# A change to a kernel

A Trainium2 kernel in raw Bass. Each change is traced through the code before it is run; then its result is given, and at the end why.

## The inputs

From the reference program:

~~~python
D_MODEL = 1024
BATCH = 1
SEQ = 1024
DEPTH = 1
SB_HEADS = 16
SB_HEAD_DIM = 64
SB_WIDTH = SB_HEADS * SB_HEAD_DIM
SB_BLOCK = 128
GLA_HEADS = 4
GLA_KEY_WIDTH = D_MODEL // 2
GLA_VALUE_WIDTH = D_MODEL
GLA_DK = GLA_KEY_WIDTH // GLA_HEADS
GLA_DV = GLA_VALUE_WIDTH // GLA_HEADS
GLA_GATE_RANK = 16
GLA_GATE_TAU = 16.0
GLA_CHUNK = 64
D_FF = -(-8 * D_MODEL // (3 * 256)) * 256
RMS_EPS = 1e-6
IN_SIZES = (SB_WIDTH, SB_WIDTH, SB_WIDTH,
            GLA_KEY_WIDTH, GLA_KEY_WIDTH, GLA_VALUE_WIDTH, GLA_VALUE_WIDTH, GLA_GATE_RANK,
            D_MODEL, D_MODEL)
IN_WIDTH = sum(IN_SIZES)
kernel_name = "hybrid_stickbreak_gla_gated_block"
_drawn_inputs = setup_inputs
def setup_inputs(seed: int = 0) -> dict:
    key = jax.random.key(seed)
    ks = jax.random.split(key, 16)
    f32 = jnp.float32
    nrm = lambda k, shape, fan_in: jax.random.normal(k, shape, f32) * (fan_in ** -0.5)
    gain = lambda k, shape: 1.0 + 0.02 * jax.random.normal(k, shape, f32)
    return {
        "x": jax.random.normal(ks[0], (BATCH, SEQ, D_MODEL), f32),
        "norm1_g": gain(ks[1], (DEPTH, D_MODEL)),
        "w_in": nrm(ks[2], (DEPTH, D_MODEL, IN_WIDTH), D_MODEL),
        "sb_q_norm_g": gain(ks[3], (DEPTH, SB_HEAD_DIM)),
        "sb_k_norm_g": gain(ks[4], (DEPTH, SB_HEAD_DIM)),
        "gla_gate_w2": nrm(ks[5], (DEPTH, GLA_GATE_RANK, GLA_KEY_WIDTH), GLA_GATE_RANK),
        "gla_gate_b": 0.1 * jax.random.normal(ks[6], (DEPTH, GLA_KEY_WIDTH), f32),
        "gla_out_norm_g": gain(ks[7], (DEPTH, GLA_DV)),
        "w_branch_sb": nrm(ks[8], (DEPTH, SB_WIDTH, D_MODEL), SB_WIDTH),
        "w_branch_gla": nrm(ks[9], (DEPTH, GLA_VALUE_WIDTH, D_MODEL), GLA_VALUE_WIDTH),
        "w_out": nrm(ks[10], (DEPTH, D_MODEL, D_MODEL), D_MODEL),
        "norm2_g": gain(ks[11], (DEPTH, D_MODEL)),
        "w_ffn_gate": nrm(ks[12], (DEPTH, D_MODEL, D_FF), D_MODEL),
        "w_ffn_up": nrm(ks[13], (DEPTH, D_MODEL, D_FF), D_MODEL),
        "w_ffn_down": nrm(ks[14], (DEPTH, D_FF, D_MODEL), D_FF),
    }
def setup_inputs(seed=0):
    import zlib
    import numpy as np
    out = dict(_drawn_inputs(seed))
    spreads = {}
    factors = {'norm1_g': 3.243,
     'sb_q_norm_g': 22.578,
     'sb_k_norm_g': 29.11,
     'gla_gate_b': 3.792,
     'gla_out_norm_g': 8.0,
     'norm2_g': 11.349}
    for name, (base, spread) in spreads.items():
        noise = np.random.default_rng([zlib.crc32(name.encode()), seed]).standard_normal(out[name].shape)
        drawn = base * np.exp(spread * noise) if base else spread * noise
        out[name] = __import__('jax').numpy.asarray(drawn.astype(out[name].dtype))
    for name, factor in factors.items():
        out[name] = (out[name] * factor).astype(out[name].dtype)
    return out
~~~

## The kernel

This version passes the check below. Parts that the changes do not touch are left out, as marked.

~~~python
from contextlib import ExitStack
import numpy as np
import concourse.bass as bass
from concourse import mybir
F32 = mybir.dt.float32
F32R = mybir.dt.float32r
I32 = mybir.dt.int32
BF16 = mybir.dt.bfloat16
ALU = mybir.AluOpType
ACT = mybir.ActivationFunctionType
AX_X = mybir.AxisListType.X
ds = bass.ds
P = 128
S = 1024
D = 1024
KT = D // P
TT = S // P
# ... lines 18 to 22 left out
GLA_HEADS, GLA_DK, GLA_DV = 4, 128, 256
# ... lines 24 to 29 left out
GLQ, GLK, GLV, GLR, GLLR = 3072, 3584, 4096, 5120, 6144
# ... lines 31 to 48 left out
class Weights:
# ... lines 50 to 72 left out
    def split(self, pool, lot, step, done=None):
# ... lines 74 to 81 left out
        for at in (slice(0, D // 2), slice(D // 2, D)):
            ins = self.nc.gpsimd.tensor_tensor(lo[:, at], raw[:, at], hi[:, at], ALU.subtract)
# ... lines 84 to 108 left out
def make_constants(nc, pool, c, made):
    chain = Chain(pool, made)
# ... lines 111 to 157 left out
def stick_breaking(nc, c, hT, w_in, qk_gains, osb_t, gates_t, W, following, ot, ot_out, ot_read, ogla_t, z0, y, y_in):
    with ExitStack() as ctx:
# ... lines 160 to 184 left out
        G = [ps(f"g{h}", [P, HALF]) for h in range(NH)]
# ... lines 186 to 229 left out
        with nc.Block() as block:
# ... lines 231 to 312 left out
            def _(pe):
# ... lines 314 to 399 left out
                def branch_tile(it, k):
# ... lines 401 to 405 left out
                    for half in range(NH):
                        at = slice(half * HALF, (half + 1) * HALF)
                        for n, (wp, xp) in enumerate(((0, 0), (0, 1), (1, 0))):
# ... lines 409 to 544 left out
            def _(dve):
# ... lines 546 to 557 left out
                def low_q(prep, half):
                    dve.wait_ge(q_high, NH * prep + half + 1)
                    at = slice(half * HALF, (half + 1) * HALF)
                    nc.vector.tensor_tensor(q_st[:, 1, at], G[half][:], q_st[:, 0, at], ALU.subtract
# ... lines 562 to 591 left out
                def low_k(prep, half):
                    dve.wait_ge(k_high, NH * prep + half + 1)
                    at = slice(half * HALF, (half + 1) * HALF)
                    nc.vector.tensor_tensor(k_st[:, 1, at], k_new[:, at], k_st[:, 0, at], ALU.subtract
# ... lines 596 to 608 left out
                def differ(prep, half, use):
                    dve.wait_ge(vt_copied, 1 + 2 * prep + half + 1)
                    at = slice(half * HALF, (half + 1) * HALF)
                    nc.vector.tensor_tensor(steps[:, at], vt[:, at], G[half][:], ALU.subtract
                                            ).then_inc(g_free[half], 1)
                def low_v(prep, part):
                    dve.wait_ge(v_high, 2 * prep + part + 1)
                    at = [v[:, 4 * part:4 * part + 4, :, x, :] for x in range(2)]
                    nc.vector.tensor_tensor(at[1], v_block(part), at[0], ALU.subtract).then_inc(v_ready, 1)
# ... lines 618 to 645 left out
                def wt_low(it, m, last):
# ... lines 647 to 649 left out
                    nc.vector.tensor_tensor(wt_lo[:, m % 2, a:HALF], weight_bank(m, last)[:, a:HALF], wt_hi[:, m % 2, a:HALF],
                                            ALU.subtract).then_inc(lo_ready, 1)
                def branch_low(i):
                    dve.wait_ge(og_high, i + 1)
                    nc.vector.tensor_tensor(hT[1][:, i, :], og[:, i % BRANCH_RING, :], hT[0][:, i, :], ALU.subtract
# ... lines 655 to 706 left out
def norm_and_linear_attention(nc, c, hT, x, x_ssq, x_gain, w_in, w2, gate_b, out_gain, ogla_t, gates_t, W, first_tiles,
# ... lines 708 to 712 left out
    with ExitStack() as ctx:
# ... lines 714 to 726 left out
        with ExitStack() as place:
            rows = place.enter_context(nc.sbuf_tensor("norm1_rows", [P, TT, D], F32))
# ... lines 729 to 748 left out
        G = [ps(f"g{h}", [P, HALF]) for h in range(NH)]
# ... lines 750 to 762 left out
        made = sem("made")
# ... lines 764 to 794 left out
        with nc.Block() as block:
            @block.sync
            def _(sp):
# ... lines 798 to 812 left out
                cols = [(GLQ, GLA_DK), (GLK, GLA_DK), (GLV, GLA_DV), (GLV + P, GLA_DV), (GLR, GLA_DV), (GLR + P, GLA_DV)]
                for n, (col, _) in enumerate(cols):
                    if n >= 2:
                        W.load(sp, 0, n, weight_cols(w_in, col))
                def body(it, last):
                    for n, (col, width) in enumerate(cols):
# ... lines 819 to 833 left out
            def _(pool):
# ... lines 835 to 841 left out
                chain = Chain(pool, made)
# ... lines 843 to 867 left out
            def _(pe):
# ... lines 869 to 905 left out
                def first_half_tile(half):
# ... lines 907 to 910 left out
                    for n, (a, b) in enumerate(((w_hi, x_hi), (w_hi, x_lo), (w_lo, x_hi))):
# ... lines 912 to 921 left out
                def low_rank(half):
# ... lines 923 to 926 left out
                    for n, (part, k) in enumerate(steps):
# ... lines 928 to 1006 left out
            def _(act):
# ... lines 1008 to 1053 left out
                def high(n):
                    half, k = n // KT, n % KT
                    act.wait_ge(turned, n + 1)
                    nc.scalar.activation(h_hi[:, k, half * HALF:(half + 1) * HALF], turn[n % len(turn)], ACT.Copy,
                                         scale=x_g[:, k:k + 1]).then_inc(h_high, 1)
# ... lines 1059 to 1062 left out
                for n in range(GROUPS):
                    high(n)
# ... lines 1065 to 1149 left out
            def _(dve):
# ... lines 1151 to 1167 left out
                def low(n):
                    half, k = n // KT, n % KT
                    at = slice(half * HALF, (half + 1) * HALF)
                    dve.wait_ge(h_high, n + 1)
                    if n == 0:
                        dve.wait_ge(x_gain_ready, 1)
                    nc.vector.scalar_tensor_tensor(h_lo[:, k, at], turn[n % len(turn)], x_g[:, k:k + 1], h_hi[:, k, at],
                                                   ALU.mult, ALU.subtract).then_inc(h_split, 1)
# ... lines 1176 to 1181 left out
                for n in range(GROUPS):
                    low(n)
# ... lines 1184 to 1187 left out
                nc.vector.tensor_tensor(lr_both[:, :, LR_LOW:LR_COLS], lr_raw[:], lr_both[:, :, 0:LR], ALU.subtract
# ... lines 1189 to 1191 left out
                nc.vector.tensor_tensor(w2_st[64:P, :], w2_raw[64:P, :], w2_st[64:P, :], ALU.subtract).then_inc(w2_split, 1)
                dve.wait_ge(w2_split, 2)
                def stack_low_rank(half):
# ... lines 1195 to 1199 left out
                    for row in (LR_LOW, 64 + LR_LOW):
                        nc.vector.tensor_tensor(lr_st[row:row + LR, at], lr_t[:, at], lr_st[0:LR, at], ALU.subtract
# ... lines 1202 to 1209 left out
                def cumulate(prep, use):
# ... lines 1211 to 1218 left out
                    chain.link(nc.vector.tensor_tensor(e1, e1, e0, ALU.subtract))
# ... lines 1220 to 1226 left out
                def next_decay(prep, use):
# ... lines 1228 to 1230 left out
                    chain.link(nc.vector.tensor_tensor(decay[:, 1, :], decay[:, 1, :], decay[:, 0, :], ALU.subtract))
                def next_scan(prep):
                    nc.vector.tensor_tensor_scan(C[:], keep[:], decay[:, 1, :], 0.0, ALU.mult, ALU.add).then_inc(d_ready, 1)
                def exponents(prep, task):
# ... lines 1235 to 1237 left out
                    if task == 1:
                        view = lambda t: t.rearrange("p (c t) -> p c t", t=P)
                        nc.vector.tensor_tensor(view(e), view(C[:])[:, :, P - 1:P].to_broadcast([P, CHUNKS, P]),
                                                view(C[:]), ALU.subtract).then_inc(d_ready, 1)
# ... lines 1242 to 1245 left out
                    nc.vector.tensor_tensor(eb[:, :, 0, :], mid, cb[:, :, 0, :], ALU.subtract)
                    nc.vector.tensor_tensor(eb[:, :, 1, :], cb[:, :, 1, :], mid, ALU.subtract).then_inc(d_ready, 1)
# ... lines 1248 to 1274 left out
                dve.wait_ge(made, N_MADE)
# ... lines 1276 to 1378 left out
def merge_and_project(nc, o_t, osb_out, gates_t, weights, w_out, x, y, y_in, gla_parts, gla_acc, W, merged, ssq, next_gain, gain_in,
# ... lines 1380 to 1385 left out
    with ExitStack() as ctx:
# ... lines 1387 to 1417 left out
        with nc.Block() as block:
# ... lines 1419 to 1452 left out
            def _(pool):
                def step(i, u, last):
                    j = 2 * i + u
                    for n, done in enumerate((base(j) - NH * SB_STEP, base(j), base(j) + NH)):
# ... lines 1457 to 1504 left out
            def _(dve):
# ... lines 1506 to 1508 left out
                def sb_term(at, j, first=False):
# ... lines 1510 to 1513 left out
                    for half in range(NH):
                        cols = slice(half * HALF, (half + 1) * HALF)
                        dve.wait_ge(pe_done, at + per_half * (half + 1))
                        nc.vector.tensor_tensor(merged[:, cols], acc[0][half], sig[:, 0, cols], ALU.mult
                                                ).then_inc(acc_free, 1)
                def merge(at, j):
                    dve.wait_ge(sig_loaded[1], 16 * (j + 1))
                    for half in range(NH):
                        cols = slice(half * HALF, (half + 1) * HALF)
                        dve.wait_ge(pe_done, at + half + 1)
                        nc.vector.tensor_tensor(sig[:, 1, cols], acc[1][half], sig[:, 1, cols], ALU.mult
                                                ).then_inc(acc_free, 1)
                        dve.wait_ge(acc_free, 4 + 4 * j + NH + half + 1)
                        nc.vector.tensor_tensor(merged[:, cols], merged[:, cols], sig[:, 1, cols], ALU.add
                                                ).then_inc(m_ready, 1)
                    for half in range(NH):
                        cols = slice(half * HALF, (half + 1) * HALF)
                        dve.wait_ge(m_high, NH * j + half + 1)
                        b = j == LAST if isinstance(j, int) else 0
                        nc.vector.tensor_tensor(m_lo[b][:, cols], merged[:, cols], m_hi[b][:, cols], ALU.subtract
                                                ).then_inc(m_split, 1)
                def prologue():
                    for k in range(KT):
                        dve.wait_ge(hi_done, k + 1)
                        nc.vector.tensor_tensor(parts[0][1][:, k, :], y[:, k, :], parts[0][0][:, k, :],
                                                ALU.subtract).then_inc(lo_done, 1)
# ... lines 1540 to 1575 left out
            def _(pe):
# ... lines 1577 to 1581 left out
                def row_tile(b, step, k, inc):
                    w = W.tile(step)
                    for half in range(NH):
                        for n, (wp, xp) in enumerate(((0, 0), (0, 1), (1, 0))):
# ... lines 1586 to 1598 left out
                def out_products(bank, o, b, n, start, stop):
                    hi, lo = W.hi[:, n % 2, :], W.lo[:, n % 2, :]
                    rows, cols = slice(o // NH * P, (o // NH + 1) * P), slice((o % NH) * HALF, (o % NH + 1) * HALF)
                    for q, (x, w) in enumerate(((m_hi[b], hi), (m_hi[b], lo), (m_lo[b], hi))):
                        ins = nc.tensor.matmul(bank, x[:, rows], w[:, cols], start=(start and q == 0), stop=(stop and q == 2))
# ... lines 1604 to 1636 left out
        return gain_all
def norm_and_feed_forward(nc, c, ssq, y, g_all, xg, work, raw_g, raw_in, w_gate, w_up, w_down, out):
    PAIR = 2 * P
    N = FF // PAIR
    KH = KT // 2
    Q = KH * P
    RING = 4
    NP = 14
    PP = TT // 2
    NG = TT // 2
    ND = 7 * NG
    SLOTS_PER = NP + 7
    ROOT_CHAIN = 12
    P1, P2, P3, P5, P6, P7, P4 = range(7)
    ORDER = (P1, P2, P5, P3, P6, P7, P4)
    D_ORDER = (P1, P2, P6, P5, P7, P3, P4)
    FIRST_ORDER = (P1, P2, P3, P5, P6, P7, P4)
    G, U = 0, 1
    with ExitStack() as ctx:
        sb = lambda n, shape, dt=F32, stack=ctx: stack.enter_context(nc.sbuf_tensor(f"ff_{n}", shape, dt))
        sem = lambda n: ctx.enter_context(nc.semaphore(f"ff_{n}"))
        sb("below_raw", [P, 64])
        sb("raw_g_place", [P, KT, PAIR])
        raw = [raw_g, sb("raw_u", [P, KT, PAIR])]
        with ExitStack() as norm:
            t_tmp = sb("t_tmp", [P, 4, KH, P], stack=norm)
        with ExitStack() as place:
            raw_d = sb("raw_d", [P, 2, D], stack=place)
        last_d = sb("last_d", [P, 2, D], F32R)
        s_tmp = [sb(f"s_tmp_{n}", [P, KH, P]) for n in "gu"]
        h = [[sb(f"h{op}_{n}", [P, KH, HALF], F32R) for n in ("hi", "lo")] for op in range(4)]
        sb("y_place", [P, TT, D])
        h += [[sb(f"h{op}_{n}", [P, KH, HALF], F32R) for n in ("hi", "lo")] for op in range(4, 7)]
        w_slot = [[sb(f"w_{n}{i}", [P, KH, P], F32R) for n in ("hi", "lo")] for i in range(RING)]
        w_hi, w_lo = [w[0] for w in w_slot], [w[1] for w in w_slot]
        with ExitStack() as norm:
            sb("below_gain", [P, 6 * D], stack=norm)
            sb("gain_place", [P, D], stack=norm)
            b12 = sb("b12", [P, 2, KH, P], stack=norm)
# ... lines 1676 to 1688 left out
        y_raw = {P1: u_11, P2: u_12, P4: u_22, P7: s_3, P5: u_21, P6: u_11, P3: s_4}
        y_lo = {P1: lo_11, P5: u_21_lo, P6: s_2_lo, P3: s_4_lo, P7: s_3_lo, P2: u_12_lo, P4: u_22_lo}
        with ExitStack() as norm:
            tr = [norm.enter_context(nc.psum_tensor(f"ff_tr{i}", [P, KH, P], F32)) for i in range(8)]
# ... lines 1693 to 1700 left out
        b_high, b_low = sem("b_high"), sem("b_low")
# ... lines 1702 to 1715 left out
        D_CHAIN = {P1: DX, P6: DX, P7: DX, P4: DX, P5: DY, P3: DY, P2: DY}
        D_BLOCK = {P1: (0, 0), P2: (0, 0), P6: (0, 1), P3: (0, 1), P5: (1, 1), P7: (1, 1), P4: (1, 0)}
        Y_HIGH = {P1: 1, P5: 2, P2: 3, P6: 4, P4: 5, P7: 6, P3: 7}
        ROW = {P1: (0, 0), P2: (0, 1), P3: (0, 1), P5: (1, 0), P6: (0, 0), P4: (1, 1)}
        def operand(m, p):
            if p == P7:
# ... lines 1722 to 1727 left out
        b_operand = {P1: b[0][0], P2: b[1][0], P3: b[1][1], P4: b[0][0], P5: s_tmp[U][:], P6: b[0][1], P7: s_tmp[G][:]}
        def down_operand(j):
            return b_operand[D_ORDER[j]]
        def down_slot(j):
            if D_ORDER[j] == P4:
                return block_of(last_d, 1, 0), block_of(last_d, 0, 0)
            return w_hi[ring(j)][:], w_lo[ring(j)][:]
        def d_read(j, g, ch):
            return 4 + ND * ch + NG * j + g + 1
# ... lines 1737 to 1740 left out
        ring = lambda n: (NP + n) % RING
        with nc.Block() as block:
            @block.sync
            def _(sp):
# ... lines 1745 to 1750 left out
                load_pair(U, w_up, 0)
# ... lines 1752 to 1754 left out
                with sp.Fori(0, N - 1, 1) as ch:
# ... lines 1756 to 1758 left out
                    load_pair(U, w_up, ch * PAIR + PAIR)
                    sp.wait_ge(d_done, ND * ch + ND)
                    load_down(ch * PAIR + PAIR)
                for j in (1, 4, 5, 6):
                    for g in range(NG):
                        mi, nh = D_BLOCK[D_ORDER[j]]
                        t, cols = NG * mi + g, slice(nh * HALF, (nh + 1) * HALF)
                        sp.wait_ge(d_free, d_read(j, g, N - 1))
                        sp.dma_start(out[t * P:(t + 1) * P, cols], y[:, t, cols]).then_inc(out_done, 16)
                sp.wait_ge(out_done, 16 * TT * NH)
            @block.gpsimd
            def _(pool):
                def low(slot, m, p, count):
                    pool.wait_ge(w_high, count)
                    nc.gpsimd.tensor_tensor(w_lo[slot][:], operand(m, p), w_hi[slot][:], ALU.subtract
                                            ).then_inc(w_ready, 1)
                def sums_1(m, ch):
                    (a11, a21, a22) = (raw[m][:, 0:KH, 0:P], raw[m][:, 0:KH, P:PAIR], raw[m][:, KH:KT, P:PAIR])
                    pool.wait_ge(raw_loaded[m], 16 * ch + 16)
                    nc.gpsimd.tensor_tensor(s_tmp[m][:], a11, a21, ALU.subtract).then_inc(s_made, 1)
                    pool.wait_ge(s_made, 8 * ch + 2 * m + 1)
                    nc.gpsimd.tensor_tensor(a21, a21, a22, ALU.add).then_inc(s_made, 1)
                def sum_2(m, ch, at):
                    pool.wait_ge(s_made, 8 * ch + 2 * m + 2)
                    pool.wait_ge(w_ready, at + m + 1)
                    nc.gpsimd.tensor_tensor(raw[m][:, 0:KH, 0:P], raw[m][:, KH:KT, P:PAIR], s_tmp[m][:], ALU.subtract
                                            ).then_inc(s_made, 1)
                def sum_4(m, ch, at):
                    a12 = raw[m][:, KH:KT, 0:P]
                    pool.wait_ge(s_made, 8 * ch + 5 + m)
                    pool.wait_ge(w_ready, at + m + 3)
                    nc.gpsimd.tensor_tensor(a12, a12, raw[m][:, 0:KH, 0:P], ALU.subtract).then_inc(s_made, 1)
                def gate_up(ch, slot, at):
                    for n, p in enumerate(ORDER):
                        for m in (G, U):
                            low(slot(2 * n + m), m, p, at + 2 * n + m + 1)
                        if p == P7:
                            b_sums(ch)
                        if p == P2:
                            for m in (G, U):
                                sums_1(m, ch)
                        if p == P5:
                            for m in (G, U):
                                sum_2(m, ch, at)
                            for m in (G, U):
                                sum_4(m, ch, at)
                def first_gate_up(norm):
                    pool.wait_ge(dve_step, ROOT_CHAIN)
                    for m in (G, U):
                        low(m, m, P1, 1 + m)
                        sums_1(m, 0)
                    for m in (G, U):
                        low(2 + m, m, P2, 3 + m)
                    norm(0)
                    for m in (G, U):
                        sum_2(m, 0, 0)
                    for m in (G, U):
                        sum_4(m, 0, 0)
                    norm(1)
                    for m in (G, U):
                        low(m, m, P3, 5 + m)
                    norm(2)
                    for m in (G, U):
                        low(2 + m, m, P5, 7 + m)
                    norm(3)
                    for n, p in enumerate(ORDER):
                        if n >= 4:
                            for m in (G, U):
                                low((2 * n + m) % RING, m, p, 2 * n + m + 1)
                        if p == P7:
                            b_sums(0)
                def down_low(j, ch):
                    pool.wait_ge(w_high, d_first(ch) + j + 1)
                    hi, lo = down_slot(j)
                    nc.gpsimd.tensor_tensor(lo, down_operand(j), hi, ALU.subtract).then_inc(w_ready, 1)
                def b_sums(ch):
                    (b11, b12), (b21, b22) = b
                    pool.wait_ge(raw_loaded[2], 16 * ch + 16)
                    pool.wait_ge(w_ready, first(ch) + 12)
                    nc.gpsimd.tensor_tensor(s_tmp[U][:], b12, b11, ALU.subtract).then_inc(b_made, 1)
                    nc.gpsimd.tensor_tensor(s_tmp[G][:], b22, b12, ALU.subtract).then_inc(b_made, 1)
                    pool.wait_ge(b_made, 4 * ch + 2)
                    nc.gpsimd.tensor_tensor(b12, b22, s_tmp[U][:], ALU.subtract).then_inc(b_made, 1)
                def b_sum_4(ch):
                    pool.wait_ge(w_ready, d_first(ch) + 2)
                    pool.wait_ge(b_made, 4 * ch + 3)
                    nc.gpsimd.tensor_tensor(b[0][0], b[1][0], b[0][1], ALU.subtract).then_inc(b_made, 1)
                def y_sum(p, ch):
                    if p == P3:
                        pool.wait_ge(y_ready, 4 * ch + 4)
                    pool.wait_ge(y_summed, 2 * ch + 2)
                    nc.gpsimd.tensor_tensor(y_raw[p], u[3] if p == P3 else u[2], y_raw[P6], ALU.subtract
                                            ).then_inc(y_summed_pool, 1)
                def y_low_pool_part(p, ch):
                    pool.wait_ge(y_high, 7 * ch + Y_HIGH[p])
                    if p == P4:
                        pool.wait_ge(y_summed_pool, 2 * ch + 1)
                    nc.gpsimd.tensor_tensor(y_lo[p][:], y_raw[p], y_hi[p][:], ALU.subtract).then_inc(y_low_pool, 1)
                def down_block(ch):
                    for j in range(4):
                        down_low(j, ch)
                    y_sum(P7, ch)
                    down_low(4, ch)
                    y_low_pool_part(P7, ch)
                    b_sum_4(ch)
                    y_sum(P3, ch)
                    down_low(5, ch)
                    y_low_pool_part(P3, ch)
                    down_low(6, ch)
                    y_low_pool_part(P4, ch)
                def norm_low(pair):
                    cols = slice(pair * P, (pair + 1) * P)
                    for n, op in ((2, P6), (3, P4)):
                        pool.wait_ge(t_high, 4 * pair + n + 1)
                        nc.gpsimd.tensor_tensor(h[op][1][:, :, cols], t_tmp[:, n, :, :], h[op][0][:, :, cols],
                                                ALU.subtract).then_inc(t_low_pool, 1)
                first_gate_up(norm_low)
                with pool.Fori(0, N - 1, 1) as ch:
                    down_block(ch)
                    gate_up(ch + 1, lambda n: n % RING, first(ch) + SLOTS_PER)
                down_block(N - 1)
            @block.scalar
            def _(act):
# ... lines 1882 to 1886 left out
                    scale(tile)
                def first_high(half, i):
                    op, cols = (P1, P2)[half], slice(i * P, (i + 1) * P)
                    act.wait_ge(tr_done, half * PP + i + 1)
                    nc.scalar.copy(h[op][0][:, :, cols], tr[2 * i + half][:]).then_inc(b_high, 1)
                def pair_high(pair):
                    cols = slice(pair * P, (pair + 1) * P)
                    act.wait_ge(pair_done, 4 * pair + 1)
                    if pair >= 2:
                        act.wait_ge(t_made, 4 * (pair - 1))
                    nc.scalar.copy(b12[:, pair % 2, :, :], tr[2][:]).then_inc(b12_kept, 1)
                    act.wait_ge(pair_done, 4 * pair + 3)
                    nc.scalar.copy(h[P3][0][:, :, cols], tr[6][:]).then_inc(b_high, 1)
                    for n, op in enumerate((P5, P7, P6, P4)):
                        act.wait_ge(t_made, 4 * pair + n + 1)
                        nc.scalar.copy(h[op][0][:, :, cols], t_tmp[:, n, :, :]).then_inc(t_high, 1)
                def high(slot, n, ch, order=ORDER):
                    m, p = n % 2, order[n // 2]
                    if p == P1 or p == P2 or p == P4:
                        act.wait_ge(raw_loaded[m], 16 * ch + 16)
                    else:
                        act.wait_ge(s_made, 8 * ch + {P3: 7 + m, P5: 2 * m + 2, P6: 5 + m, P7: 2 * m + 1}[p])
                    nc.scalar.copy(w_hi[slot][:], operand(m, p)).then_inc(w_high, 1)
                def down_high(j, ch):
                    p = D_ORDER[j]
                    if p in (P1, P2, P3):
                        act.wait_ge(raw_loaded[2], 16 * ch + 16)
                    else:
                        act.wait_ge(b_made, 4 * ch + {P5: 1, P7: 2, P6: 3, P4: 4}[p])
                    nc.scalar.copy(down_slot(j)[0], down_operand(j)).then_inc(w_high, 1)
                def keep(dst, bank):
                    nc.scalar.copy(dst[:], bank[:]).then_inc(kept, 1)
                def sigmoid(q, ch):
                    g = cg[C_GATE[q]]
# ... lines 1921 to 1923 left out
                def y_round(p, ch):
                    if p in (P1, P2, P4):
                        act.wait_ge(y_ready, 4 * ch + {P1: 1, P2: 4, P4: 3}[p])
                    elif p in (P7, P3):
                        act.wait_ge(y_summed_pool, 2 * ch + {P7: 1, P3: 2}[p])
                    else:
                        act.wait_ge(y_summed, 2 * ch + {P5: 1, P6: 2}[p])
                    nc.scalar.copy(y_hi[p][:], y_raw[p]).then_inc(y_high, 1)
                def down_block(ch):
                    y_round(P5, ch)
                    y_round(P2, ch)
                    y_round(P6, ch)
                    act.wait_ge(d_done, ND * ch + NG)
                    down_high(4, ch)
                    y_round(P4, ch)
                    act.wait_ge(d_done, ND * ch + 2 * NG)
                    down_high(5, ch)
                    y_round(P7, ch)
                    down_high(6, ch)
                def gate_up(ch, slot, made=0, order=ORDER):
                    for i in range(NP):
                        act.wait_ge(gu_done, NP * ch + i + 1)
                        if i < 2:
                            keep((cg[0], u[0])[i], X[i])
                        if i == 4:
                            sigmoid(0, ch)
                        if i == 5:
                            y_round(P1, ch)
                        if i in (6, 7):
                            keep((cg[0], u[2])[i - 6], Y[i - 6])
                        if i == 8:
                            keep(cg[1], X[G])
                        if i == 9:
                            keep(u[1], X[U])
                        if i == 10:
                            sigmoid(1, ch)
                        if i == 12:
                            sigmoid(3, ch)
                        if i + RING >= NP:
                            down_high(i + RING - NP, ch)
                        if i == 11:
                            sigmoid(2, ch)
                        if made <= i < NP - RING:
                            high(slot(i + RING), i + RING, ch, order)
                scale(EARLY_SCALED)
                high(0, 0, 0)
                for i in range(PP):
                    first_high(0, i)
                late_scale(PP)
                for i in range(PP):
                    first_high(1, i)
                high(1, 1, 0)
                high(2, 2, 0)
                late_scale(PP + 1)
                high(3, 3, 0)
                pair_high(0)
                late_scale(PP + 2)
                pair_high(1)
                for n in (4, 5):
                    act.wait_ge(gu_done, n - RING + 1)
                    high(n % RING, n, 0, FIRST_ORDER)
                pair_high(2)
                pair_high(3)
                gate_up(0, lambda n: n % RING, 2, FIRST_ORDER)
                with act.Fori(0, N - 1, 1) as ch:
                    down_block(ch)
                    for n in range(RING):
                        act.wait_ge(d_done, ND * ch + NG * (n + 3))
                        high(n, n, ch + 1)
                        if n == 0:
                            y_round(P3, ch)
                    gate_up(ch + 1, lambda n: n % RING)
                down_block(N - 1)
                y_round(P3, N - 1)
            @block.vector
            def _(dve):
                chain = Chain(dve, dve_step)
                dve.sem_inc(d_free, 4)
                tt = nc.vector.tensor_tensor
                def last_scale():
                    tile = TT - 1
                    nc.vector.scalar_tensor_tensor(xg_tile(xg, tile), by_quarter(y[:, tile, :]), work[:, TT + tile:TT + tile + 1],
                                                   by_quarter(g_all[:]), ALU.mult, ALU.mult).then_inc(last_scaled, 1)
                def first_low(i, half):
                    cols = slice(i * P, (i + 1) * P)
                    op = (P1, P2)[half]
                    dve.wait_ge(b_high, half * PP + i + 1)
                    tt(h[op][1][:, :, cols], tr[2 * i + half][:], h[op][0][:, :, cols], ALU.subtract).then_inc(b_low, 1)
                def combine(pair):
                    cols = slice(pair * P, (pair + 1) * P)
                    b11, b22, b21 = tr[3][:], tr[6][:], tr[7][:]
                    copied = b12[:, pair % 2, :, :]
                    t1, t3, t2, t4 = [t_tmp[:, n, :, :] for n in range(4)]
                    dve.wait_ge(b12_kept, pair + 1)
                    dve.wait_ge(pair_done, 4 * pair + 2)
                    need(dve, t_low_dve, 2 * pair - 1)
                    tt(t1, copied, b11, ALU.subtract).then_inc(t_made, 1)
                    dve.wait_ge(b_high, 2 * PP + pair + 1)
                    need(dve, t_low_dve, 2 * pair)
                    tt(t3, b22, copied, ALU.subtract).then_inc(t_made, 1)
                    def low_5():
                        dve.wait_ge(t_high, 4 * pair + 1)
                        tt(h[P5][1][:, :, cols], t1, h[P5][0][:, :, cols], ALU.subtract).then_inc(t_low_dve, 1)
                    if pair == PP - 1:
                        low_5()
                    dve.wait_ge(t_made, 4 * pair + 1)
                    need(dve, t_low_pool, 2 * pair - 1)
                    tt(t2, b22, t1, ALU.subtract).then_inc(t_made, 1)
                    dve.wait_ge(pair_done, 4 * pair + 4)
                    dve.wait_ge(t_made, 4 * pair + 3)
                    need(dve, t_low_pool, 2 * pair)
                    tt(t4, b21, t2, ALU.subtract).then_inc(t_made, 1)
                    tt(h[P3][1][:, :, cols], b22, h[P3][0][:, :, cols], ALU.subtract).then_inc(b_low, 1)
                    if pair < PP - 1:
                        low_5()
                    dve.wait_ge(t_high, 4 * pair + 2)
                    tt(h[P7][1][:, :, cols], t3, h[P7][0][:, :, cols], ALU.subtract).then_inc(t_low_dve, 1)
                def y_low_part(p, ch):
                    dve.wait_ge(y_high, 7 * ch + Y_HIGH[p])
                    if p == P5:
                        dve.wait_ge(y_summed, 2 * ch + 2)
                    tt(y_lo[p][:], y_raw[p], y_hi[p][:], ALU.subtract).then_inc(y_low, 1)
                def y_sum_1(ch):
                    dve.wait_ge(y_ready, 4 * ch + 3)
                    tt(y_raw[P5], u[1], u[2], ALU.add).then_inc(y_summed, 1)
                def y_sum_2(ch):
                    dve.wait_ge(y_low, 4 * ch + 1)
                    dve.wait_ge(y_summed, 2 * ch + 1)
                    tt(y_raw[P6], y_raw[P5], u[0], ALU.subtract).then_inc(y_summed, 1)
                def step(ch, after, o, a, b, op):
                    dve.wait_ge(c_step, STEPS * ch + after)
                    tt(o[:], a[:], b[:], op).then_inc(c_step, 1)
                def hidden(q, ch):
                    dve.wait_ge(sig_ready, 4 * ch + q + 1)
                    tt(u[q], u[q], cg[C_GATE[q]], ALU.mult).then_inc(y_ready, 1)
# ... lines 2059 to 2062 left out
                def gate_up(ch):
                    product_done(2, ch, 1)
                    tt(cg[0], A[G][:], cg[0], ALU.add).then_inc(c_step, 1)
                    product_done(3, ch, 2)
                    tt(u[0], A[U][:], u[0], ALU.add).then_inc(c_step, 1)
                    step(ch, 2, u[0], u[0], cg[0], ALU.mult)
                    hidden(0, ch)
                    y_low_part(P1, ch)
                    product_done(8, ch, 5)
                    tt(cg[1], Y[G][:], cg[1], ALU.add).then_inc(c_step, 1)
                    step(ch, 4, cg[1], E[G], cg[1], ALU.add)
                    product_done(9, ch, 6)
                    tt(u[1], Y[U][:], u[1], ALU.add).then_inc(c_step, 1)
                    step(ch, 6, u[1], E[U], u[1], ALU.add)
                    step(ch, 7, u[1], u[1], cg[1], ALU.mult)
                    product_done(10, ch, 0)
                    tt(cg[0], X[G][:], cg[0], ALU.add).then_inc(c_step, 1)
                    hidden(1, ch)
                    product_done(11, ch, 0)
                    tt(u[2], X[U][:], u[2], ALU.add).then_inc(c_step, 1)
                    step(ch, 10, u[2], u[2], cg[0], ALU.mult)
                    hidden(2, ch)
                    y_sum_1(ch)
                    dve.wait_ge(sig_ready, 4 * ch + 4)
                    tt(cg[1], X[G][:], cg[1], ALU.mult).then_inc(c_step, 1)
                def add(j, g, ch):
                    p = D_ORDER[j]
                    mi, nh = D_BLOCK[p]
                    at = y[:, NG * mi + g, nh * HALF:(nh + 1) * HALF]
                    dve.wait_ge(d_done, ND * ch + NG * j + g + 1)
                    if p in (P2, P7):
                        dve.wait_ge(d_free, d_read(j - 1, g, ch))
                    tt(at, D_CHAIN[p][g][:], at, ALU.add).then_inc(d_free, 1)
                def down_block(ch):
                    dve.wait_ge(gu_done, NP * ch + NP)
                    dve.wait_ge(c_step, STEPS * ch + STEPS)
                    tt(u[3], X[U][:], cg[1], ALU.mult).then_inc(y_ready, 1)
                    y_sum_2(ch)
                    y_low_part(P2, ch)
                    y_low_part(P6, ch)
                    for j in range(7):
                        for g in range(NG):
                            add(j, g, ch)
                        if j == 0:
                            y_low_part(P5, ch)
                late = slice(PP, TT)
                ms, root, u_tmp = [work[:, n * TT:(n + 1) * TT][:, late] for n in range(3)]
                chain.link(nc.vector.tensor_scalar(ms, ssq[:, late], 1.0 / D, EPS, ALU.mult, ALU.add))
                rsqrt(nc, chain, ms, root, u_tmp)
                assert chain.n == ROOT_CHAIN
                for half in range(2):
                    for i in range(PP):
                        first_low(i, half)
                last_scale()
                for pair in range(PP):
                    combine(pair)
                gate_up(0)
                with dve.Fori(0, N - 1, 1) as ch:
                    down_block(ch)
                    gate_up(ch + 1)
                down_block(N - 1)
            @block.tensor
            def _(pe):
                def flip(bank, tile, x):
                    for q in range(KH):
                        ins = nc.tensor.transpose(tr[bank][:, q, :], xg_tile(xg, tile)[:, x, q, :], c["ident"][:])
                    return ins
                def transposes(pair):
                    if pair == PP - 1:
                        pe.wait_ge(last_scaled, 1)
                    else:
                        pe.wait_ge(rows_scaled, 2 + pair)
                    pe.wait_ge(b_low, 2 * PP + pair)
                    need(pe, t_made, 4 * pair)
                    for x in range(2):
                        flip(2 + 4 * x, PP + pair, x).then_inc(pair_done, 1)
                        flip(3 + 4 * x, pair, x).then_inc(pair_done, 1)
                def multiply(slot, bank, op):
                    start = op in (P1, P2, P3, P5)
                    passes = ((w_hi, 0), (w_hi, 1), (w_lo, 0))
                    for n, (w, part) in enumerate(passes):
                        for k in range(KH):
                            ins = nc.tensor.matmul(bank[:], w[slot][:, k, :], h[op][part][:, k, :],
                                                   start=(start and n == 0 and k == 0), stop=(n == 2 and k == KH - 1),
                                                   skip_group_check=not start)
                    ins.then_inc(gu_done, 1)
                def gate_up(ch, slot, at, norm=False):
                    for n, p in enumerate(FIRST_ORDER if norm else ORDER):
                        for m in (G, U):
                            if norm and p in (P1, P2, P3):
                                pe.wait_ge(b_low, {P1: PP + m, P2: 2 * PP, P3: 3 * PP}[p])
                            elif norm and p == P5:
                                pe.wait_ge(t_low_dve, 2 * PP - 1)
                            elif norm and p == P7:
                                pe.wait_ge(t_low_dve, 2 * PP)
                            elif norm:
                                pe.wait_ge(t_low_pool, {P6: 2 * PP - 1, P4: 2 * PP}[p])
                            pe.wait_ge(w_ready, at + 2 * n + m + 1)
                            bank = {P1: X, P2: A, P3: E, P5: Y, P6: X, P7: X, P4: X}[p][m]
                            if p in (P1, P2, P5, P3) and not norm:
                                free = {P1: (5, 0), P2: (5, 2), P5: (6, 0), P3: (6, 2)}[p]
                                pe.wait_ge(d_free, d_read(free[0], free[1] + m, ch - 1))
                            if p == P6:
                                pe.wait_ge(kept, 6 * ch + 1 + m)
                            if p == P7:
                                pe.wait_ge(kept, 6 * ch + 5 + m)
                            if p == P4:
                                pe.wait_ge(c_step, STEPS * ch + 9 + m)
                            multiply(slot(2 * n + m), bank, p)
                            if norm and p in (P1, P2):
                                transposes(2 * n + m)
                def down_block(ch):
                    for j, p in enumerate(D_ORDER):
                        pe.wait_ge(w_ready, d_first(ch) + j + 1)
                        if p == P2:
                            pe.wait_ge(y_high, 7 * ch + Y_HIGH[p])
                        elif p in (P1, P6, P5):
                            pe.wait_ge(y_low, 4 * ch + {P1: 1, P6: 3, P5: 4}[p])
                        else:
                            pe.wait_ge(y_low_pool, 3 * ch + {P7: 1, P3: 2, P4: 3}[p])
                        if j == 0:
                            pe.wait_ge(c_step, STEPS * ch + 7)
                        if j == 1:
                            pe.wait_ge(y_ready, 4 * ch + 4)
                        hi, lo = [w.rearrange("p k c -> p (k c)") for w in down_slot(j)]
                        start = p in (P1, P5, P2)
                        passes = ((y_hi[p], hi), (y_hi[p], lo), (y_lo[p], hi))
                        def multiply_group(g, first, last):
                            for n in range(first, last):
                                part, w = passes[n]
                                ins = nc.tensor.matmul(D_CHAIN[p][g][:], part[:, g * P:(g + 1) * P], w,
                                                       start=(start and n == 0), stop=(n == 2), skip_group_check=not start)
                            return ins
                        if p == P2:
                            for g in range(NG):
                                multiply_group(g, 0, 2)
                            pe.wait_ge(y_low, 4 * ch + 2)
                            for g in range(NG):
                                multiply_group(g, 2, 3).then_inc(d_done, 1)
                            continue
                        for g in range(NG):
                            if j >= 2:
                                pe.wait_ge(d_free, d_read(j - 2, g, ch))
                            multiply_group(g, 0, 3).then_inc(d_done, 1)
                for half in range(2):
                    for i in range(PP):
                        if i == EARLY_SCALED:
                            pe.wait_ge(rows_scaled, 1)
                        flip(2 * i + half, i, half).then_inc(tr_done, 1)
                gate_up(0, lambda n: n % RING, 0, norm=True)
                with pe.Fori(0, N - 1, 1) as ch:
                    down_block(ch)
                    gate_up(ch + 1, lambda n: n % RING, first(ch) + SLOTS_PER)
                down_block(N - 1)
def layer(nc, x, norm1_g, w_in, sb_q_norm_g, sb_k_norm_g, gla_gate_w2, gla_gate_b, gla_out_norm_g,
          w_branch_sb, w_branch_gla, w_out, norm2_g, w_ffn_gate, w_ffn_up, w_ffn_down, out):
    scratch = lambda n, rows: nc.dram_tensor(n, [rows, S], F32, kind="Internal").ap()
# ... lines 2220 to 2273 left out
~~~

## The check

Each version is built for the chip and then run in the instruction-level simulator with its race detector on. The run must end, and the outputs must be finite and agree with the reference within bounds. A version can fail by a data race, a semaphore race, a deadlock, NaN or inf, wrong values, a read of memory that it has not written, or a refusal by the build. The simulator fills memory that was never written with NaN and refuses most reads of bytes that still belong to an earlier tile.

## Change 1, to the kernel above

~~~diff
--- before.py
+++ after.py
@@ -1650,7 +1650,6 @@
     P1, P2, P3, P5, P6, P7, P4 = range(7)
     ORDER = (P1, P2, P5, P3, P6, P7, P4)
     D_ORDER = (P1, P2, P6, P5, P7, P3, P4)
-    FIRST_ORDER = (P1, P2, P3, P5, P6, P7, P4)
     G, U = 0, 1
     with ExitStack() as ctx:
         sb = lambda n, shape, dt=F32, stack=ctx: stack.enter_context(nc.sbuf_tensor(f"ff_{n}", shape, dt))
@@ -1810,16 +1809,16 @@
                     for m in (G, U):
                         low(2 + m, m, P2, 3 + m)
                     norm(0)
+                    norm(1)
                     for m in (G, U):
                         sum_2(m, 0, 0)
                     for m in (G, U):
-                        sum_4(m, 0, 0)
-                    norm(1)
-                    for m in (G, U):
-                        low(m, m, P3, 5 + m)
+                        low(m, m, P5, 5 + m)
                     norm(2)
                     for m in (G, U):
-                        low(2 + m, m, P5, 7 + m)
+                        sum_4(m, 0, 0)
+                    for m in (G, U):
+                        low(2 + m, m, P3, 7 + m)
                     norm(3)
                     for n, p in enumerate(ORDER):
                         if n >= 4:
@@ -1900,8 +1899,8 @@
                     for n, op in enumerate((P5, P7, P6, P4)):
                         act.wait_ge(t_made, 4 * pair + n + 1)
                         nc.scalar.copy(h[op][0][:, :, cols], t_tmp[:, n, :, :]).then_inc(t_high, 1)
-                def high(slot, n, ch, order=ORDER):
-                    m, p = n % 2, order[n // 2]
+                def high(slot, n, ch):
+                    m, p = n % 2, ORDER[n // 2]
                     if p == P1 or p == P2 or p == P4:
                         act.wait_ge(raw_loaded[m], 16 * ch + 16)
                     else:
@@ -1940,7 +1939,7 @@
                     down_high(5, ch)
                     y_round(P7, ch)
                     down_high(6, ch)
-                def gate_up(ch, slot, made=0, order=ORDER):
+                def gate_up(ch, slot, made=0):
                     for i in range(NP):
                         act.wait_ge(gu_done, NP * ch + i + 1)
                         if i < 2:
@@ -1964,7 +1963,7 @@
                         if i == 11:
                             sigmoid(2, ch)
                         if made <= i < NP - RING:
-                            high(slot(i + RING), i + RING, ch, order)
+                            high(slot(i + RING), i + RING, ch)
                 scale(EARLY_SCALED)
                 high(0, 0, 0)
                 for i in range(PP):
@@ -1981,10 +1980,10 @@
                 pair_high(1)
                 for n in (4, 5):
                     act.wait_ge(gu_done, n - RING + 1)
-                    high(n % RING, n, 0, FIRST_ORDER)
+                    high(n % RING, n, 0)
                 pair_high(2)
                 pair_high(3)
-                gate_up(0, lambda n: n % RING, 2, FIRST_ORDER)
+                gate_up(0, lambda n: n % RING, 2)
                 with act.Fori(0, N - 1, 1) as ch:
                     down_block(ch)
                     for n in range(RING):
@@ -2113,9 +2112,10 @@
                 for half in range(2):
                     for i in range(PP):
                         first_low(i, half)
-                last_scale()
                 for pair in range(PP):
                     combine(pair)
+                    if pair == 1:
+                        last_scale()
                 gate_up(0)
                 with dve.Fori(0, N - 1, 1) as ch:
                     down_block(ch)
@@ -2147,7 +2147,7 @@
                                                    skip_group_check=not start)
                     ins.then_inc(gu_done, 1)
                 def gate_up(ch, slot, at, norm=False):
-                    for n, p in enumerate(FIRST_ORDER if norm else ORDER):
+                    for n, p in enumerate(ORDER):
                         for m in (G, U):
                             if norm and p in (P1, P2, P3):
                                 pe.wait_ge(b_low, {P1: PP + m, P2: 2 * PP, P3: 3 * PP}[p])
@@ -2194,13 +2194,12 @@
                                                        start=(start and n == 0), stop=(n == 2), skip_group_check=not start)
                             return ins
                         if p == P2:
-                            for g in range(NG):
+                            for g in range(2):
                                 multiply_group(g, 0, 2)
                             pe.wait_ge(y_low, 4 * ch + 2)
-                            for g in range(NG):
+                            for g in range(2):
                                 multiply_group(g, 2, 3).then_inc(d_done, 1)
-                            continue
-                        for g in range(NG):
+                        for g in range(2 if p == P2 else 0, NG):
                             if j >= 2:
                                 pe.wait_ge(d_free, d_read(j - 2, g, ch))
                             multiply_group(g, 0, 3).then_inc(d_done, 1)
~~~

### Trace

1. The diff in order.
 - `FIRST_ORDER` is deleted, so the first chunk uses `ORDER` = P1, P2, P5, P3, P6, P7, P4.
 - Pool `first_gate_up` becomes norm(0), norm(1), sum_2, low P5 into slots 0/1 (`w_high` 5, 6), norm(2), sum_4, low P3 into slots 2/3 (`w_high` 7, 8), norm(3).
 - Scalar `high`, its `gate_up` and the calls for n = 4, 5 lose the order argument.
 - Vector `last_scale()` moves from before combine(0) to after combine(1).
 - PE `gate_up` enumerates `ORDER`.
 - PE `down_block`, P2: groups 0 and 1 are split around the `y_low` wait; groups 2 and 3 run all three passes afterwards.

2. Weight operands of P5. Scalar `high(4)` waits `gu_done` 1 and `s_made` 2; `high(5)` waits `gu_done` 2 and `s_made` 4. Pool sums_1(G) gives `s_made` 1, 2 and sums_1(U) gives 3, 4, each after that operand's P1 low. P5 reads a21 after `a21 + a22`. Could sum_2, now running near it, spoil it? sum_2 writes `raw[m][:, 0:KH, 0:P]`, the a11 block, and reads a22 and s_tmp; a21 is untouched. Its waits `s_made` 2m+2 and `w_ready` m+1 cover the P1 reader. It produces `s_made` 5, 6.

3. Weight operands of P3. sum_4 rewrites a12 after `s_made` 5+m and `w_ready` m+3. The latter follows low P2, which followed the Scalar copy of P2 (`w_high` 3+m). It produces `s_made` 7, 8. Scalar `high(6)` under `ORDER` is P3, G and waits `s_made` 7; `high(7)` waits 8. The values agree with the new Pool order, and all `s_made` increments still come from Pool in one sequence.

4. Slots. `high(4)` overwrites w_hi[0] after `gu_done` 1; low P5 writes w_lo[0] after `w_high` 5, hence after PE read slot 0. `high(6)` writes slot 2 after `gu_done` 3, and `high(7)` writes slot 3 after `gu_done` 4. Low P3 follows `w_high` 7 and 8. PE waits `w_ready` 5, 6 for P5 and 7, 8 for P3, matching Pool's sequence.

5. Is there a cycle among Pool, Scalar, Vector and PE?
 - Pool norm(1) needs `t_high` 7, 8 from pair_high(1), which Scalar issues before `high(4)`. combine(1) reaches `t_made` 8 with `t_low_pool` 2, from norm(0). That much runs.
 - PE transposes(2) needs `t_made` 8 and `b_low` 10, both supplied. combine(2)'s last product needs `t_low_pool` 4, given by norm(0) and norm(1), both now before low P5.
 - norm(2) needs `t_high` 11, 12 from pair_high(2), which follows `high(5)`. `high(5)` needs `gu_done` 2 and `s_made` 4 only.
 - transposes(3) needs `last_scaled` 1, `b_low` 11 and `t_made` 12. `last_scale` carries no wait and sits before combine(2), so it is never behind transposes(3).
 - combine(3) needs `t_low_pool` 5 and 6, supplied by norm(2). pair_high(3) can finish, then Scalar issues `high(6)`, `high(7)`. Pool's low P3 precedes norm(3), but nothing in pair_high(3) needs norm(3). P6 and P4 need `t_low_pool` 7, 8, which norm(3) gives after low P3. The chain ends.

6. Activations of P5. PE waits `t_low_dve` 7. combine(0..2) give two each; the seventh is the early `low_5()` of pair 3, which waited `t_high` 13, so all columns of h[P5] are written. For P3, `b_low` 12 is the P3 low of pair 3, after `b_high` 12. Both operands are complete.

7. PSUM. Could P5, now issued before the `b_low` 12 wait, overwrite a transpose bank still to be read? In combine(3) the order is t1 (reads tr[3]), t3 (reads tr[6]), low_5, then t2 (tr[6]), t4 (tr[7]), P3 low (tr[6]). So after `t_low_dve` 7 banks 2 and 3 are drained: tr[2] by the Scalar copy behind `b12_kept`, tr[3] by t1. Banks 6 and 7 are not. The question is where Y lies.

8. The lines naming X, A, E, Y are left out. Printed waits narrow them: P1 waits `b_low` 4, then 5, which fits X in banks 0 and 1. P2 is issued while transposes use 2, 3, 6, 7, so A fits 4 and 5. The steady-state waits tie X+A to DY[0..3] and Y+E to DX[0..3]: P5 waits DX groups 0, 1 and P3 waits DX groups 2, 3. In ascending order DX is 2, 3, 6, 7, placing Y at 2, 3 and E at 6, 7. That is an inference. The special early `low_5()` for the last pair also fits a P5 product allowed to start before banks 6 and 7 are drained. Under this placement P3 into E waits `b_low` 12, whose instruction is issued after t2 and t4. PSUM reads by t4 come before P3 low, with `t_made` 16 behind them. If Y were 6, 7, P5 would collide with t2, t4 and P3 low.

9. `last_scale`. It writes tile 7 of xg; the only reader is transposes(3), `flip(.., PP + 3, ..)`, behind `last_scaled`. Any writer of that place between the old and new positions would have ruined the old data, so the later write meets none. Its inputs y tile 7, work and g_all: y is first changed by `add` much later. Overlays of gain_place by chunk buffers are left out, but Scalar's first `keep` follows pair_high(3), whose `pair_done` 13 follows transposes(3), which waited `last_scaled`. That orders those Scalar writes.

10. First chunk consumers. Scalar copies Y at i = 6, 7 after `gu_done` 7, 8; P5 products are 5 and 6, so Y is finished. Vector reads Y and E again only after product_done(8) or (9), past P3. P6 into X waits `kept`, unchanged. The consumers were written for both orders.

11. Down block, P2 (j = 1). For g = 0, 1: passes 0, 1; `y_low` 4ch+2; pass 2 with `d_done`. Then `range(2, NG)` runs g = 2, 3 with start at pass 0 and stop at pass 2. Each g has its own DY bank, so no start flag clears another sum. `d_done` still rises in order g = 0..3. For other p the range starts at 0. `j >= 2` is false for P2, and `y_ready` 4ch+4 together with `c_step` cover the banks, as already awaited at the top. For ch = 0, a middle ch and N-1 the counts are four per j.

12. Weighing. Semaphore counts, slots and operand order close on printed lines, and no cycle appears. The riskiest new access is P5's first matmul into Y while Vector still reads tr[6] and tr[7]; `pe.wait_ge(t_low_dve, 2 * PP - 1)` closes it if Y is banks 2 and 3, as the group numbering suggests. A pass is forecast; the residual risk is a data race on a PSUM bank.

Verdict before the run: it passes the check (chance of passing: 82 in 100).

### Result

The version passed the check.

## Why change 1 passed

A near version failed with a data race:

~~~text
PsumBankConflict: PSUM bank conflict (core 0): PE WRITE(ff_e_g) and the earlier DVE READ(ff_tr6) both use PSUM bank 6, partitions 0-31, and nothing orders them: the earlier instruction is DVE instruction #1576 and engine PE is only synchronized with DVE instructions through #1575.
Prior Instruction I-8367 : DVE TensorTensor wait:S[ff_t_low_pool]>=5 out=[dt.float32@ff_t_tmp_set+1024:[[2048, 128], [1, 512]]] in=[dt.float32@ff_tr6_set:[[512, 128], [1, 512]], dt.float32@ff_t_tmp_set:[[2048, 128], [1, 512]]] op=AluOpType.subtract  update:S[ff_t_made]++1
[cut]
~~~

From that version to this one (the hunks that bear on the fault; 6 others are left out):

~~~diff
--- before.py
+++ after.py
@@ -1811,14 +1810,14 @@
                         low(2 + m, m, P2, 3 + m)
                     norm(0)
+                    norm(1)
                     for m in (G, U):
                         sum_2(m, 0, 0)
                     for m in (G, U):
-                        sum_4(m, 0, 0)
-                    norm(1)
-                    for m in (G, U):
-                        low(m, m, P3, 5 + m)
+                        low(m, m, P5, 5 + m)
                     norm(2)
                     for m in (G, U):
-                        low(2 + m, m, P5, 7 + m)
+                        sum_4(m, 0, 0)
+                    for m in (G, U):
+                        low(2 + m, m, P3, 7 + m)
                     norm(3)
                     for n, p in enumerate(ORDER):
@@ -1982,8 +1981,8 @@
                 for n in (4, 5):
                     act.wait_ge(gu_done, n - RING + 1)
-                    high(n % RING, n, 0, FIRST_ORDER)
+                    high(n % RING, n, 0)
                 pair_high(2)
                 pair_high(3)
-                gate_up(0, lambda n: n % RING, 2, FIRST_ORDER)
+                gate_up(0, lambda n: n % RING, 2)
                 with act.Fori(0, N - 1, 1) as ch:
                     down_block(ch)
@@ -2025,8 +2024,6 @@
                         dve.wait_ge(t_high, 4 * pair + 1)
                         tt(h[P5][1][:, :, cols], t1, h[P5][0][:, :, cols], ALU.subtract).then_inc(t_low_dve, 1)
-                    def low_3():
-                        tt(h[P3][1][:, :, cols], b22, h[P3][0][:, :, cols], ALU.subtract).then_inc(b_low, 1)
                     if pair == PP - 1:
-                        low_3()
+                        low_5()
                     dve.wait_ge(t_made, 4 * pair + 1)
                     need(dve, t_low_pool, 2 * pair - 1)
@@ -2036,7 +2033,7 @@
                     need(dve, t_low_pool, 2 * pair)
                     tt(t4, b21, t2, ALU.subtract).then_inc(t_made, 1)
+                    tt(h[P3][1][:, :, cols], b22, h[P3][0][:, :, cols], ALU.subtract).then_inc(b_low, 1)
                     if pair < PP - 1:
-                        low_3()
-                    low_5()
+                        low_5()
                     dve.wait_ge(t_high, 4 * pair + 2)
                     tt(h[P7][1][:, :, cols], t3, h[P7][0][:, :, cols], ALU.subtract).then_inc(t_low_dve, 1)
@@ -2150,5 +2148,5 @@
                     ins.then_inc(gu_done, 1)
                 def gate_up(ch, slot, at, norm=False):
-                    for n, p in enumerate(FIRST_ORDER if norm else ORDER):
+                    for n, p in enumerate(ORDER):
                         for m in (G, U):
                             if norm and p in (P1, P2, P3):
~~~

The easiest place to break was the first chunk's PE writes over `tr` banks that pair 3 still needs. P5 is now issued before P3. Besides `w_ready` 5 and 6, whose weights Scalar copies before pair_high(2), it waits only for `pe.wait_ge(t_low_dve, 2 * PP - 1)`, which is 7. The early `low_5()` supplies it after t1 and t3, before t2 and t4 read tr[6] and tr[7]. So P5 must not write banks 6 or 7, and Y in 2 and 3 is likely.

P3 goes into E, whose `ff_e_g` the message puts in bank 6. Its `b_low` 12 now comes from a low issued after t4. Also, `w_ready` 7 needs `w_high` 7, which Scalar issues after pair_high(3) has waited for `t_made` 16.

The near version called `low_3()` before t2 for the last pair and multiplied P3 third, with weights copied before pair_high(2). The blamed read waits `S[ff_t_low_pool]>=5` and takes `ff_tr6`: it is t2 of pair 3, #1576. PE was synchronized only through #1575, which fits `low_3()`. The rule, from the message, is that a bank's reader must be ordered before PE writes that bank. The kernel before this change, also with P3 third, was protected by issuing P3's low after t4.

On a chip. No chip run of this version is shown, and a pass in the simulator leaves that open.

The trace in hindsight. The forecast was right. Steps 7 and 8 decided it, by sorting which `tr` banks are drained at `t_low_dve` 7 and at `b_low` 12. Step 8's placement of X, A, Y and E was a guess over left-out lines; the message confirms bank 6 for `ff_e_g`, and the pass supports Y away from tr[6] and tr[7]. Step 8's "with `t_made` 16 behind them" holds through `w_ready` 7, a chain it did not spell out. Step 9 rested on left-out overlays: besides Scalar's `keep`, the writes of combine(0) and combine(1) now precede `last_scale`'s reads, and the passing simulator run settles that for the simulator only.

To carry over. When products are reordered so that one starts earlier on PSUM banks that earlier tensors used, list every remaining reader of those banks and check that the semaphore value the PE waits for is incremented after the last of them, directly or through the weight chain.
